# A change to a kernel

A Trainium2 kernel in Tile. Each change is traced through the code before it is run; then its result is given, and at the end why.

## The inputs

From the reference program:

~~~python
D_MODEL = 1024
BATCH = 1
SEQ = 1024
DEPTH = 1
GRID_W = 64
CTX_LEN = 256
GLA_HEADS = 4
GLA_DK = D_MODEL // 2
GLA_DV = D_MODEL
GLA_HK = GLA_DK // GLA_HEADS
GLA_HV = GLA_DV // GLA_HEADS
GLA_RANK = 16
GLA_GATE_NORM = 16.0
GLA_CHUNK = 64
CONV_CH = D_MODEL
CONV_K = 3
N_EXPERTS = 16
EC_CAPACITY = 2
D_EXPERT = 2 * D_MODEL
N_MOD = 6
EPS = 1e-6
P_IN = 2 * GLA_DK + 2 * GLA_DV + 2 * GLA_RANK + 3 * CONV_CH + 2 * D_MODEL
kernel_name = "hybrid_gla_shortconv_ecmoe_dit"
_drawn_inputs = setup_inputs
def setup_inputs(seed: int = 0) -> dict:
    key = jax.random.key(seed)
    ks = jax.random.split(key, 21)
    D = D_MODEL
    def nrm(k, shape, s):
        return jax.random.normal(k, shape, jnp.float32) * s
    return {
        "x": nrm(ks[0], (BATCH, SEQ, D), 1.0),
        "c": nrm(ks[1], (BATCH, D), 1.0),
        "ctx": nrm(ks[2], (BATCH, CTX_LEN, D), 1.0),
        "c_ctx": nrm(ks[3], (D,), 1.0),
        "w_ada": nrm(ks[4], (DEPTH, D, N_MOD * D), 0.5 * D ** -0.5),
        "b_ada": nrm(ks[5], (DEPTH, N_MOD * D), 0.01),
        "norm1_g": 1.0 + nrm(ks[6], (DEPTH, D), 0.05),
        "norm2_g": 1.0 + nrm(ks[7], (DEPTH, D), 0.05),
        "w_in": nrm(ks[8], (DEPTH, D, P_IN), D ** -0.5),
        "gla_w_a_up": nrm(ks[9], (DEPTH, 2, GLA_RANK, GLA_DK), GLA_RANK ** -0.5),
        "gla_b_a": nrm(ks[10], (DEPTH, 2, GLA_DK), 0.1),
        "gla_norm_g": 1.0 + nrm(ks[11], (DEPTH, GLA_HV), 0.05),
        "gla_w_o": nrm(ks[12], (DEPTH, GLA_DV, D), GLA_DV ** -0.5),
        "conv_w": nrm(ks[13], (DEPTH, CONV_K, CONV_CH), CONV_K ** -0.5),
        "conv_w_out": nrm(ks[14], (DEPTH, CONV_CH, D), CONV_CH ** -0.5),
        "merge_w_out": nrm(ks[15], (DEPTH, D, D), D ** -0.5),
        "router_w": nrm(ks[16], (DEPTH, D, N_EXPERTS), D ** -0.5),
        "exp_w_gate": nrm(ks[17], (DEPTH, N_EXPERTS, D, D_EXPERT), D ** -0.5),
        "exp_w_up": nrm(ks[18], (DEPTH, N_EXPERTS, D, D_EXPERT), D ** -0.5),
        "exp_w_down": nrm(ks[19], (DEPTH, N_EXPERTS, D_EXPERT, D), D_EXPERT ** -0.5),
        "final_g": 1.0 + nrm(ks[20], (D,), 0.05),
    }
def setup_inputs(seed=0):
    import zlib
    import numpy as np
    out = dict(_drawn_inputs(seed))
    spreads = {}
    factors = {'ctx': 5.584,
     'c_ctx': 8.0,
     'b_ada': 5.036,
     'norm2_g': 4.853,
     'gla_w_a_up': 2.853,
     'gla_b_a': 8.0,
     'gla_norm_g': 8.0}
    for name, (base, spread) in spreads.items():
        noise = np.random.default_rng([zlib.crc32(name.encode()), seed]).standard_normal(out[name].shape)
        drawn = base * np.exp(spread * noise) if base else spread * noise
        out[name] = __import__('jax').numpy.asarray(drawn.astype(out[name].dtype))
    for name, factor in factors.items():
        out[name] = (out[name] * factor).astype(out[name].dtype)
    return out
~~~

## The kernel

This version passes the check below. Parts that the changes do not touch are left out, as marked.

~~~python
from contextlib import ExitStack
import concourse.bass as bass
import concourse.tile as tile
from concourse import mybir
from concourse.masks import make_identity
from concourse._compat import with_exitstack
F32 = mybir.dt.float32
F32R = mybir.dt.float32r
I32 = mybir.dt.int32
U32 = mybir.dt.uint32
U8 = mybir.dt.uint8
BF16 = mybir.dt.bfloat16
AF = mybir.ActivationFunctionType
OP = mybir.AluOpType
AX = mybir.AxisListType
D = 1024
N = 1024
NCTX = 256
KT = 8
H = 4
DK = 128
DV = 256
C = 128
NCH = N // C
NE = 16
CAP = 128
DE = 2048
EPS = 1e-6
O_Q, O_K, O_V, O_G, O_LR, O_U, O_BG, O_CG, O_RG, O_RC = 0, 512, 1024, 2048, 3072, 3104, 4128, 5152, 6176, 7200
@with_exitstack
def block_kernel(ctx: ExitStack, tc, x, c, cx, c_ctx, w_ada, b_ada, norm1_g, norm2_g, w_in, w_a_up, b_a,
# ... lines 32 to 34 left out
    V, S, G, T = nc.vector, nc.scalar, nc.gpsimd, nc.tensor
# ... lines 36 to 39 left out
    def open_pool(name, side="left", bufs=1):
        cm = tc.tile_pool(name=name, bufs=bufs, side=side, reuse_waits="tile")
        return cm, cm.__enter__()
    def close(cm):
        cm.__exit__(None, None, None)
    dram = ctx.enter_context(tc.tile_pool(name="dram", bufs=1, space=bass.MemoryType.DRAM))
    psum = ctx.enter_context(tc.tile_pool(name="psum", bufs=8, space=bass.MemoryType.PSUM))
    const = ctx.enter_context(tc.tile_pool(name="const", bufs=1))
    small = ctx.enter_context(tc.tile_pool(name="small", bufs=2))
    xpool = ctx.enter_context(tc.tile_pool(name="xp", bufs=8))
    wp, wts = open_pool("wts")
    def X(name, dt=F32R):
        return xpool.tile([128, 2048], dt, name=name, tag="X", bufs=8)
    def ps(name="ps"):
        return psum.tile([128, 512], F32, name=name, tag="ps")
    def split(hi, lo, src):
        S.copy(hi, src)
        V.tensor_sub(lo, src, hi.bitcast(F32))
    def mm3(p, a, b, first, last):
        T.matmul(p, a[0], b[0], start=first, stop=False)
        T.matmul(p, a[0], b[1], start=False, stop=False)
        T.matmul(p, a[1], b[0], start=False, stop=last)
    def drain(gen, n=None):
        i = 0
        while n is None or i < n:
            try:
                next(gen)
            except StopIteration:
                return True
            i += 1
        return False
    class Stream:
        def __init__(self, units, load, halve, ahead_load, ahead_split):
            self.u, self.load, self.halve = units, load, halve
            self.al, self.asp = ahead_load, ahead_split
            self.nl = self.ns = self.nu = 0
            self.raw, self.out = {}, {}
        def fill(self, n=None):
            while self.nl < min(len(self.u), self.ns + (n or (self.al(self.ns) if callable(self.al) else self.al))):
                self.raw[self.nl] = self.load(self.u[self.nl])
                self.nl += 1
        def get(self, ahead=None):
            i = self.nu
            self.nu += 1
            want = min(len(self.u), i + 1 + (self.asp if ahead is None else ahead))
            while self.ns < want:
                self.fill()
                self.out[self.ns] = self.halve(self.u[self.ns], self.raw.pop(self.ns))
                self.ns += 1
                self.fill()
            return self.out.pop(i)
    WRAW, WHL = 3, 3
    def w_load(u):
        src, nk, cols, scale = u
        raw = wts.tile([128, 1024], F32, name="wraw", tag="wraw", bufs=WRAW)
        nc.sync.dma_start(raw.rearrange("p (k c) -> p k c", k=nk), src.rearrange("(k p) c -> p k c", p=128))
        return raw
    def w_halve(u, raw):
        src, nk, cols, scale = u
# ... lines 99 to 101 left out
        hi = wts.tile([128, 1024], F32R, name="whi", tag="whi", bufs=WHL)
        lo = wts.tile([128, 1024], F32R, name="wlo", tag="wlo", bufs=WHL)
# ... lines 104 to 115 left out
    units = []
    def uz(src, scale=None):
        units.append((src, 8, 128, scale))
    def um(src):
        units.append((src[0:512], 4, 256, None))
        units.append((src[512:1024], 4, 256, None))
# ... lines 122 to 143 left out
    def get_m():
        a, b = ws.get(2), ws.get(2)
        return lambda k: (a if k < 4 else b)(k % 4)
    mhalf = const.tile([128, 8], F32, name="mhalf")
    V.memset(mhalf, -0.5)
    def rstd_of(dst, ssq, n, cols, eng=None):
        a = small.tile([128, cols], F32, name="rs_a", tag="rs_a", bufs=4)
        r = small.tile([128, cols], F32, name="rs_r", tag="rs_r", bufs=4)
        t = small.tile([128, cols], F32, name="rs_t", tag="rs_t", bufs=4)
        eng = eng or V
        eng.tensor_scalar(a, ssq, 1.0 / n, EPS, op0=OP.mult, op1=OP.add)
        G.tensor_tensor(r, a, mhalf[:, :cols], op=OP.pow)
        eng.tensor_mul(t, r, r)
        eng.tensor_mul(t, t, a)
        eng.tensor_scalar(t, t, -0.5, 1.5, op0=OP.mult, op1=OP.add)
        eng.tensor_mul(dst, r, t)
    ident = const.tile([128, 128], F32, name="ident")
    make_identity(nc, ident)
    ones = const.tile([128, 128], F32, name="ones")
    V.memset(ones, 1.0)
    jm = small.tile([128, 2, 128], I32, name="jm", bufs=1)
    G.iota(jm, pattern=[[0, 2], [1, 128]], base=0, channel_multiplier=-1)
    maskf = const.tile([128, 256], U8, name="maskf")
    maskb = const.tile([128, 256], U8, name="maskb")
    V.tensor_scalar(maskf, jm.rearrange("p a b -> p (a b)"), 0, None, op0=OP.is_ge)
    V.tensor_scalar(maskb, jm.rearrange("p a b -> p (a b)"), 0, None, op0=OP.is_le)
    vrow = small.tile([128, 128], F32, name="vrow", bufs=1)
    V.memset(vrow, 0.0)
    r0 = 0
    VO = {}
# ... lines 174 to 186 left out
    vec = const.tile([128, 128], F32, name="vec")
    V.tensor_copy(vec, vps[:, :128])
    def vcol(nm, i=0, n=1):
        return vec[:, VO[nm] + i:VO[nm] + i + n]
    cS = const.tile([128, 2, KT], F32, name="cS")
    sg_ = small.tile([128, 2 * KT], F32, name="sg_")
    S.activation(sg_, vec[:, 0:16], AF.Exp, scale=-1.0)
    V.tensor_scalar(sg_, sg_, 1.0, None, op0=OP.add)
# ... lines 195 to 199 left out
    GB = 15
    def g4(name, dt=F32):
        return gw.tile([128, N], dt, name=name, tag="g4", bufs=GB)
    def g2(name, dt=F32):
        return gw.tile([128, 512], dt, name=name, tag="g2", bufs=4)
    q4 = g4
    def load_into(xt, src, t):
        nc.sync.dma_start(xt, src[t * 128:(t + 1) * 128, :])
        return xt
    def load_rows(src, t0, n):
        return [load_into(q4("xt"), src, t0 + t) for t in range(n)]
    def norm_rows(xs):
        for xt in xs:
            sq = gw.tile([128, D], BF16, name="sq", tag="g2", bufs=4)
            ssq = small.tile([128, 1], F32, name="ssq_h", tag="ssq_h")
            S.activation(sq, xt, AF.Square, accum_out=ssq)
            rs = small.tile([128, 1], F32, name="rs_h", tag="rs_h")
            rstd_of(rs, ssq, D, 1)
            V.tensor_scalar(xt, xt, rs, None, op0=OP.mult)
    def transposed(xs, k, p, o):
        for t, xt in enumerate(xs):
            T.transpose(p[:, o + t * 128:o + (t + 1) * 128], xt[:, k * 128:(k + 1) * 128], ident)
    def modulated(p, k, cond, hi, lo):
        w = hi.shape[1]
        y = g2("yt")
        g, b = G1[:, k, cond:cond + 1], mod[:, k, cond:cond + 1]
        if k % 2:
            V.tensor_scalar(y[:, :w], p, g, b, op0=OP.mult, op1=OP.add)
        else:
            S.activation(y[:, :w], p, AF.Identity, bias=b, scale=g)
        split(hi, lo, y[:, :w])
    xc = load_rows(cx, 0, 2)
    pairs = []
    def load_pair():
        j = len(pairs)
        t = X("adaw", F32)
        t3 = t.rearrange("p (k c) -> p k c", k=8)
        for b in range(2):
            nc.sync.dma_start(t3[:, :, b * 128:(b + 1) * 128],
                              w_ada[:, b * D + j * 128:b * D + (j + 1) * 128].rearrange("(k p) c -> p k c", p=128))
        pairs.append(t3)
    load_pair()
    lrraw = hpool.tile([128, KT, 32], F32, name="lrraw")
# ... lines 243 to 251 left out
    smask = gpool.tile([128, N + 1], BF16, name="smask")
    G.memset(smask, 1.0)
    G.memset(smask[:, 0:N + 1:C], 0.0)
    AFZ = [gpool.tile([128, 256], F32, name=f"az{d}") for d in range(2)]
    for d in range(2):
        G.memset(AFZ[d], 0.0)
    mod = const.tile([128, 16, 2], F32, name="mod")
    G1 = const.tile([128, KT, 2], F32, name="G1")
    cS32 = hpool.tile([128, KT, 32], F32, name="cS32")
    G.memset(cS32, 0.0)
    V.tensor_copy(cS32[:, :, 0:2], cS.rearrange("p a k -> p k a"))
    def ada_mm(j):
        p = ps()
        for k in range(KT):
            q = 32 * (k % 4)
            T.matmul(p[q:q + 32, :256], cS32[:, k], pairs[j][:, k], start=(k < 4), stop=(k >= 4))
        a = hpool.tile([128, 256], F32, name="ada", tag="ada", bufs=2)
        V.tensor_copy(a, p[:, :256])
        return a
    def ada_cols(j, a):
        p = ps()
        for b in range(2):
            T.transpose(p[:, b * 128:(b + 1) * 128], a[:, b * 128:(b + 1) * 128], ident)
        t = small.tile([128, 2, 2], F32, name="adat", tag="adat")
        V.tensor_reduce(t, p[:, :256].rearrange("p (b q c) -> p b c q", b=2, q=4)[:, :, 0:2, :], axis=AX.X, op=OP.add)
        V.tensor_tensor(mod[:, j:16:8, :], t, vec[:, VO["b_ada"] + j:VO["b_ada"] + 16:8, None].to_broadcast([128, 2, 2]),
                        op=OP.add)
        V.tensor_scalar(G1[:, j, :], mod[:, 8 + j, :], 1.0, vcol("g1", j), op0=OP.add, op1=OP.mult)
    def split_lr():
        for t, eng in ((lrh, 0), (lrl, 1)):
            t4 = t.rearrange("p (k a c) -> p k a c", k=8, a=4)
            if eng == 0:
                for k in range(KT):
                    S.copy(t4[:, k], lrraw[:, k, None, :].to_broadcast([128, 4, 32]))
            else:
                h4 = lrh.rearrange("p (k a c) -> p k a c", k=8, a=4)
                for k in range(KT):
                    V.tensor_tensor(t4[:, k], lrraw[:, k, None, :].to_broadcast([128, 4, 32]), h4[:, k].bitcast(F32),
                                    op=OP.subtract)
    hcX = [(q4("hch", F32R), q4("hcl", F32R)) for g in range(2)]
    hcT = [tuple(a[:, (k % 4) * 256:(k % 4 + 1) * 256] for a in hcX[k // 4]) for k in range(KT)]
    def ctx_in(k):
        p = ps()
        transposed(xc, k, p, 0)
        modulated(p[:, :NCTX], k, 1, *hcT[k])
# ... lines 297 to 302 left out
    wa = gpool.tile([96, 2, 512], F32R, name="wa")
# ... lines 304 to 311 left out
    for j in range(KT):
# ... lines 313 to 331 left out
        if j + 1 < KT:
            ctx_in(j + 1)
    def lr_out(p, w, dst):
        S.copy(dst[0:32], p[0:32, :w])
        S.copy(dst[64:96], p[64:96, :w])
        th = g2("lr_t", F32R)
        S.copy(th[32:64, :w], p[32:64, :w])
        V.tensor_sub(dst[32:64], p[32:64, :w], th[32:64, :w].bitcast(F32))
    def low_rank(src, w, dst):
        p = ps()
        for k in range(KT):
            mm3(p[:, :w], (lrh[:, k * 128:(k + 1) * 128], lrl[:, k * 128:(k + 1) * 128]), src(k), k == 0, k == KT - 1)
        lr_out(p, w, dst)
    def decay_mm(lr, d, h, p):
        T.matmul(p, wa[:, d, h * 128:(h + 1) * 128], lr, start=True, stop=True)
    def decay_in(a, m, p, d, h):
        bcol = vcol("b_a", 4 * d + h)
        S.activation(a, p, AF.Abs, bias=bcol)
        V.tensor_scalar(m, p, bcol, 0.0, op0=OP.add, op1=OP.min)
    def after(e):
        o1 = small.tile([128, 1], F32, name="o1", tag="o1")
        V.tensor_scalar(o1, e[:, 0:1], 0.0, 1.0, op0=OP.mult, op1=OP.add)
        return o1
    def scan(out, m, mk, d):
        if d == 0:
            V.tensor_tensor_scan(out, mk, m, 0.0, op0=OP.mult, op1=OP.add)
        else:
            V.tensor_tensor_scan(out[:, ::-1], mk[:, ::-1], m[:, ::-1], 0.0, op0=OP.mult, op1=OP.add)
    lrc = hpool.tile([96, NCTX], F32R, name="lrc")
    SCX = gpool.tile([128, 2, H, DV], F32, name="SCX")
# ... lines 362 to 364 left out
    def ctx_decay():
# ... lines 366 to 387 left out
        for d in range(2):
            last = NCTX - 1 if d == 0 else 0
            bl = small.tile([128, H], F32, name="bl", tag="bl")
# ... lines 391 to 399 left out
    def value_out(t, vc):
        for hf in range(2):
            (S.copy if hf else V.tensor_copy)(vc[:, hf * 512:(hf + 1) * 512], pv[t][hf])
        return vc
# ... lines 404 to 408 left out
    def hs(k, a, b):
        o = (k % 2) * 1024
        return hX[k // 2][0][:, o + a:o + b], hX[k // 2][1][:, o + a:o + b]
    def latent_half(xs, f):
        for k in range(KT):
            p = ps()
            transposed(xs, k, p, 0)
            modulated(p, k, 0, *hs(k, f * 512, (f + 1) * 512))
            yield
# ... lines 418 to 446 left out
    lrx = gpool.tile([96, N], F32R, name="lrx")
# ... lines 448 to 453 left out
    def tokens(p, w, t2):
        for b in range(2):
            t = 2 * t2 + b
            for k in range(KT):
                mm3(p[:, b * 256:(b + 1) * 256], hs(k, t * 128, (t + 1) * 128), w(k), k == 0, k == KT - 1)
    def value_block(wv, vt, t2):
        p = ps()
        tokens(p, wv, t2)
        S.copy(vt[t2 // 2][:, (t2 % 2) * 512:(t2 % 2 + 1) * 512], p)
# ... lines 463 to 471 left out
    og_d = dram.tile([8, 128, N], F32, name="og_d")
    sig_d = dram.tile([2, 8, 128, N], F32, name="sig_d")
    MID, LAST = (C // 2 - 1, C // 2), (C - 1, 0)
    def head_decay(h, E, RC, S0):
# ... lines 476 to 487 left out
        for d in range(2):
# ... lines 489 to 495 left out
            r = small.tile([128, NCH + 1], F32, name="rc", tag=f"rc{d}")
# ... lines 497 to 514 left out
    def head_start(h, RC, S0):
        for d in range(2):
            r = RC[d]
            s0 = gw.tile([128, DV], F32, name="s0", tag="sf" if d == 0 else "s0b", bufs=4 if d == 0 else 1)
            V.tensor_scalar(s0, SCX[:, d, h, :], r[:, NCH:], None, op0=OP.mult)
            S0.append(s0)
    def head_core(h, E, RC, S0, vtile, o, ssq):
        qin, kin = [E[0][0], E[1][0]], [E[0][1], E[1][1]]
        def decay_keys(d):
            kd = g4("kd")
            c0 = 0 if d == 0 else 1
            kd3, ki3 = kd.rearrange("p (c s) -> p c s", s=C), kin[d].rearrange("p (c s) -> p c s", s=C)
            V.tensor_tensor(kd3[:, c0:c0 + NCH - 1], ki3[:, c0:c0 + NCH - 1],
                            RC[d][:, c0:c0 + NCH - 1, None].to_broadcast([128, NCH - 1, C]), op=OP.mult)
            return kd
        def to_tokens(kd, kt, lo_, hi_):
            p = ps()
            for c_ in range(lo_, hi_):
                T.transpose(p[:, (c_ % 4) * 128:(c_ % 4 + 1) * 128], kd[:, c_ * 128:(c_ + 1) * 128], ident)
            S.copy(kt[:, lo_ * 128:hi_ * 128], p[:, (lo_ % 4) * 128:(lo_ % 4 + hi_ - lo_) * 128])
        def outer(kt, c_, p):
            T.matmul(p, kt[:, c_ * 128:(c_ + 1) * 128], vtile(c_), start=True, stop=True)
        def update(d, c_, p, s_in, s_out):
            V.scalar_tensor_tensor(s_out, s_in, RC[d][:, c_:c_ + 1], p, op0=OP.mult, op1=OP.add)
# ... lines 539 to 546 left out
        SB = [sb_[c_ // 4][:, (c_ % 4) * 256:(c_ % 4 + 1) * 256] for c_ in range(NCH - 1)] + [S0[1]]
# ... lines 548 to 559 left out
        SF = [S0[0]]
        def scores(j2):
            pa = ps()
            for d in range(2):
                for j in range(2):
                    c_ = 2 * j2 + j
                    T.matmul(pa[:, (2 * d + j) * 128:(2 * d + j + 1) * 128], kin[d][:, c_ * 128:(c_ + 1) * 128],
                             qin[d][:, c_ * 128:(c_ + 1) * 128], start=True, stop=True)
            for d in range(2):
                V.copy_predicated(AFZ[d], maskf if d == 0 else maskb, pa[:, d * 256:(d + 1) * 256])
            A = gw.tile([128, 256], F32, name="A", tag="A", bufs=2)
            V.tensor_add(A, AFZ[0], AFZ[1])
            return A
        def forward(j2):
            p = ps()
            cs = [c_ for c_ in (2 * j2, 2 * j2 + 1) if c_ < NCH - 1]
            for i, c_ in enumerate(cs):
                outer(ktf, c_, p[:, i * 256:(i + 1) * 256])
            for i, c_ in enumerate(cs):
                sn = gw.tile([128, DV], F32, name="sf", tag="sf", bufs=4)
                update(0, c_, p[:, i * 256:(i + 1) * 256], SF[c_], sn)
                SF.append(sn)
        A = scores(0)
        yield
        forward(0)
        for j2 in range(4):
# ... lines 586 to 596 left out
            for j in range(2):
                sq = gw.tile([128, DV], BF16, name="sqo", tag="sqo", bufs=1)
# ... lines 599 to 601 left out
            A = An
        yield
    def gate_block(which, j, f, w):
        p = ps()
        for k in range(KT):
            mm3(p, w(k), hs(k, f * 512, (f + 1) * 512), k == 0, k == KT - 1)
            if k == 3:
                yield
        sgm = g2("sgm")
        S.activation(sgm, p, AF.Sigmoid)
        nc.gpsimd.dma_start(sig_d[which, j, :, f * 512:(f + 1) * 512], sgm)
        yield
    def gates(h):
        for j in range(4):
            w = ws.get()
            for f in range(2):
                yield from gate_block(0 if h < 2 else 1, 4 * (h % 2) + j, f, w)
    def og_store(h, o, f):
        for j in range(2):
            p = ps()
            for t in range(4):
                T.transpose(p[:, t * 128:(t + 1) * 128], o[f][:, t * 256 + j * 128:t * 256 + (j + 1) * 128], ident)
            st = g2("ogs")
            S.copy(st, p)
            nc.gpsimd.dma_start(og_d[2 * h + j, :, f * 512:(f + 1) * 512], st)
    late = []
    for h in range(H):
# ... lines 629 to 661 left out
        ssq = small.tile([128, NCH], F32, name="ssq_o", tag="ssq_o")
# ... lines 663 to 668 left out
        rs = small.tile([128, NCH], F32, name="rs_o", tag="rs_o")
# ... lines 670 to 683 left out
        late.append(lambda h=h, o=o: og_store(h, o, 1))
# ... lines 685 to 689 left out
    def Y(name):
        return ypool.tile([128, 2048], F32R, name=name, tag="Y", bufs=8)
    def t2_(name):
        return cpool.tile([128, 512], F32, name=name, tag="t2", bufs=11)
    mod_d = dram.tile([4, D], F32, name="mod_d")
    onr = cpool.tile([128, 2], F32R, name="onr")
    V.tensor_copy(onr, ones[:, 0:2])
    def later_modulation():
        for i in range(8):
            acc = t2_("acc")
            c0 = 2 * D + i * 512
            for kk in range(4):
                raw = cpool.tile([128, 2, 512], F32, name="raw2", tag="raw2", bufs=1)
# ... lines 703 to 710 left out
            brow = cpool.tile([1, 512], F32, name="brow", tag="brow", bufs=1)
            nc.gpsimd.dma_start(brow, b_ada[:, c0:c0 + 512])
            ph = cpool.tile([128, 2, 512], F32, name="raw2", tag="raw2", bufs=1)
# ... lines 714 to 720 left out
    def cv(k, f):
        return cvT[k // 4][f][0][:, (k % 4) * 512:(k % 4 + 1) * 512], cvT[k // 4][f][1][:, (k % 4) * 512:(k % 4 + 1) * 512]
# ... lines 723 to 750 left out
    P_d = dram.tile([8, 128, N], F32, name="P_d")
    ogX = [[None, None], [None, None]]
    def og_load():
        for f in range(2):
            for g in range(2):
                hi, lo = X("ogh"), X("ogl")
                ogX[g][f] = (hi, lo)
                for k in range(4):
                    t = t2_("ogl")
                    nc.gpsimd.dma_start(t, og_d[4 * g + k, :, f * 512:(f + 1) * 512])
                    split(hi[:, k * 512:(k + 1) * 512], lo[:, k * 512:(k + 1) * 512], t)
                    yield
    def og(k, f):
        return ogX[k // 4][f][0][:, (k % 4) * 512:(k % 4 + 1) * 512], ogX[k // 4][f][1][:, (k % 4) * 512:(k % 4 + 1) * 512]
# ... lines 765 to 777 left out
    gt1 = cpool.tile([128, D], F32, name="gt1", tag="raw2", bufs=1)
    mgF = [[(Y("mgh"), Y("mgl")) for g in range(2)] for f in range(2)]
    mgX = [[mgF[f][g] for f in range(2)] for g in range(2)]
    def mg(k, t):
        f, o_ = t // 4, (k % 4) * 512 + (t % 4) * 128
        return mgX[k // 4][f][0][:, o_:o_ + 128], mgX[k // 4][f][1][:, o_:o_ + 128]
    MW = {}
    def merge_weights(nb):
        for kk in range(2):
            hi, lo = X("mwh"), X("mwl")
            MW[nb, kk] = (hi, lo)
            for q in range(2):
                raw = wts.tile([128, 2, 512], F32, name="wraw", tag="wraw", bufs=WRAW)
                r_ = kk * 512 + q * 256
                nc.sync.dma_start(raw, merge_w_out[r_:r_ + 256, nb * 512:(nb + 1) * 512].rearrange("(k p) c -> p k c", p=128))
                V.tensor_tensor(raw, raw, gt1[:, None, nb * 512:(nb + 1) * 512].to_broadcast([128, 2, 512]), op=OP.mult)
                split(hi[:, q * 1024:(q + 1) * 1024], lo[:, q * 1024:(q + 1) * 1024], raw.rearrange("p a b -> p (a b)"))
                yield
    for f in range(2):
# ... lines 797 to 799 left out
        for j in range(8):
            w = ws.get()
            sgm, pt = t2_("sgl"), t2_("pt")
            nc.gpsimd.dma_start(sgm, sig_d[0, j, :, f * 512:(f + 1) * 512])
            nc.gpsimd.dma_start(pt, P_d[j, :, f * 512:(f + 1) * 512])
            p = ps()
            for k in range(KT):
# ... lines 807 to 810 left out
            split(hi[:, (j % 4) * 512:(j % 4 + 1) * 512], lo[:, (j % 4) * 512:(j % 4 + 1) * 512], sgm)
            if f == 1 and j >= 3:
                drain(mw0, 1)
    mw1 = merge_weights(1)
    drain(mw1)
    close(cp)
    close(wp)
    ER1 = 3
    RING = ER1 + 8
    er1, er1p = open_pool("er1")
    eunits = []
    for e in range(NE):
        for nb in range(4):
            for src in (w_gate, w_up):
                for kk in range(2):
                    eunits.append(src[e, kk * 512:(kk + 1) * 512, nb * 512:(nb + 1) * 512])
        for n2 in range(2):
            for kk in range(4):
                eunits.append(w_down[e, kk * 512:(kk + 1) * 512, n2 * 512:(n2 + 1) * 512])
    cnt = [0]
    def ring():
        i = cnt[0]
        cnt[0] += 1
        if i % RING < ER1:
            return er1p.tile([128, 2048], F32, name="eraw", tag="eraw", bufs=ER1)
        return ypool.tile([128, 2048], F32, name="eraw2", tag="Y", bufs=8)
    xs = []
    TAIL = 4
    def e_load(src, raw=None):
        t = es.nl - len(eunits) + TAIL
        if 0 <= t < 4:
            xt = ring()
            nc.sync.dma_start(xt.rearrange("p (a c) -> p a c", a=2),
                              x1_d[t * 256:(t + 1) * 256, :].rearrange("(a p) c -> p a c", p=128))
            xs.extend([xt[:, :D], xt[:, D:]])
        if raw is None:
            raw = ring()
        nc.sync.dma_start(raw.rearrange("p (k c) -> p k c", k=4), src.rearrange("(k p) c -> p k c", p=128))
        return raw
    def e_halve(u, raw):
        hi, lo = X("ewh"), X("ewl")
        if es.ns < 4:
            S.activation(hi, raw, AF.Copy, scale=one_t)
            for q in range(4):
                q = slice(q * 512, (q + 1) * 512)
                if es.ns < 2:
                    G.tensor_sub(lo[:, q], raw[:, q], hi[:, q].bitcast(F32))
                else:
                    V.scalar_tensor_tensor(lo[:, q], raw[:, q], one_g, hi[:, q].bitcast(F32), op0=OP.mult, op1=OP.subtract)
        elif es.ns >= len(eunits) - 8:
            for q in range(4):
                q = slice(q * 512, (q + 1) * 512)
                split(hi[:, q], lo[:, q], raw[:, q])
        else:
            split(hi, lo, raw)
        return lambda k: (hi[:, k * 512:(k + 1) * 512], lo[:, k * 512:(k + 1) * 512])
    es = Stream(eunits, e_load, e_halve, lambda ns: RING + max(0, min(len(SIDE), SIDE[-1] + 1 - ns)), 2)
    SIDE = (4, 5)
    def side():
        return sp.tile([128, 2048], F32, name="side", tag="side", bufs=2)
    def e_first(*idx):
        for i in idx:
            es.raw[i] = e_load(eunits[i], side() if i in SIDE else None)
    rpc, rp = open_pool("rp", "right")
    spc, sp = open_pool("sp", "right")
    mp, mpool = open_pool("mp", "right")
    jr = mpool.tile([128, 128], I32, name="jr", tag="sq2", bufs=1)
    G.iota(jr, pattern=[[1, 128]], base=0, channel_multiplier=-1)
    oneb = rp.tile([128, 128], BF16, name="oneb")
    V.memset(oneb, 1.0)
    trib = rp.tile([128, 128], BF16, name="trib")
    V.tensor_scalar(trib, jr, 0, -1.0, op0=OP.is_le, op1=OP.mult)
    seg = rp.tile([128, 256], BF16, name="seg")
    V.memset(seg, 1.0)
    V.memset(seg[:, 0:256:8], 0.0)
    iot = mpool.tile([128, 128], I32, name="iot", tag="sq2", bufs=1)
    G.iota(iot, pattern=[[1, 128]], base=1, channel_multiplier=0)
    slots = rp.tile([128, 128], F32, name="slots")
    V.tensor_copy(slots, iot)
    pay = rp.tile([128, NE, 8, 5], BF16, name="pay")
    iop = mpool.tile([128, 2, NE, 8], I32, name="iop", tag="sq2", bufs=1)
# ... lines 892 to 895 left out
    x1_d = dram.tile([N, D], F32, name="x1_d")
    h2_d = dram.tile([N, D], F32, name="h2_d")
    mrow = mpool.tile([24, 128], F32, name="mrow", tag="x1T", bufs=1)
    nc.gpsimd.dma_start(mrow[0:16], mod_d[1:3, :].rearrange("a (r q) -> (a r) q", q=128))
    nc.gpsimd.dma_start(mrow[16:24], final_g.rearrange("(r q) -> r q", q=128))
    wr = rp.tile([128, KT, NE], F32, name="wr")
    nc.gpsimd.dma_start(wr, router_w.rearrange("(k p) e -> p k e", p=128))
    xh = [None] * 8
    def x_load(*ts):
        a = ts[0] * 128
        if len(ts) == 2:
            t2 = side().rearrange("p (a c) -> p a c", a=2)
            nc.sync.dma_start(t2, x[a:a + 256, :].rearrange("(a p) c -> p a c", p=128))
            xh[ts[0]], xh[ts[1]] = t2[:, 0], t2[:, 1]
        else:
            xh[ts[0]] = mpool.tile([128, D], F32, name="x1", tag="x1", bufs=1)
            nc.sync.dma_start(xh[ts[0]], x[a:a + 128, :])
    x_load(0, 1)
    x_load(2, 3)
    wr2 = rp.tile([128, KT, 32], F32, name="wr2")
    G.memset(wr2, 0.0)
    br = rp.tile([128, NE], F32, name="br")
    AF_ = rp.tile([128, NE, 8], F32, name="aff")
    GROUPS = ((0, 1, 2, 3), (4, 5), (6,), (7,))
    afp = [mpool.tile([128, 32 * len(g)], F32, name=f"afp{i}") for i, g in enumerate(GROUPS)]
    for a in afp:
        G.memset(a, 0.0)
    mc = rp.tile([128, 24], F32, name="mc")
    g2c = rp.tile([128, KT], F32, name="g2c")
    def router_weights():
        p = ps()
        T.transpose(p[:, :24], mrow, ident[:24, :24])
        V.tensor_copy(mc, p[:, :24])
        V.scalar_tensor_tensor(g2c, mc[:, 8:16], 1.0, vcol("g2", 0, 8), op0=OP.add, op1=OP.mult)
        V.tensor_tensor(wr2[:, :, :NE], wr, g2c[:, :, None].to_broadcast([128, KT, NE]), op=OP.mult)
        shb = mpool.tile([128, KT, 128], F32, name="shb", tag="h2", bufs=2)
        V.tensor_copy(shb, mc[:, 0:8, None].to_broadcast([128, KT, 128]))
        yield
        p = ps()
        for k in range(KT):
            T.matmul(p[:, :NE], shb[:, k], wr[:, k], start=(k == 0), stop=(k == KT - 1))
        V.tensor_copy(br, p[:, :NE])
        yield
    done = set()
    def finish_tile(t, xt):
        nc.gpsimd.dma_start(x1_d[t * 128:(t + 1) * 128, :], xt)
        sq = mpool.tile([128, D], BF16, name="sq2", tag="sq2", bufs=1)
        ssq = small.tile([128, 1], F32, name="ssq2", tag="ssq2")
        S.activation(sq, xt, AF.Square, accum_out=ssq)
        rs = small.tile([128, 1], F32, name="rs2", tag="rs2", bufs=4)
        rstd_of(rs, ssq, D, 1)
        h2 = mpool.tile([128, D], F32, name="h2", tag="h2", bufs=2)
        S.activation(h2, xt, AF.Copy, scale=rs)
        nc.gpsimd.dma_start(h2_d[t * 128:(t + 1) * 128, :], h2)
        yield
        xT = mpool.tile([128, D], F32, name="x1T", tag="x1T", bufs=1)
        for g in range(2):
            pt = ps()
            for k in range(4):
                kk = 4 * g + k
                T.transpose(pt[:, k * 128:(k + 1) * 128], xt[:, kk * 128:(kk + 1) * 128], ident)
            (S.copy if g or t < 7 else V.tensor_copy)(xT[:, g * 512:(g + 1) * 512], pt)
        yield
        pl = ps()
        for k in range(KT):
            q = 32 * (k % 4)
            T.matmul(pl[q:q + 32, :128], wr2[:, k], xT[:, k * 128:(k + 1) * 128], start=(k < 4), stop=(k >= 4))
        la = mpool.tile([128, 128], F32, name="la", tag="la", bufs=2)
        S.copy(la, pl[:, :128])
        yield
        pl = ps()
        T.transpose(pl[:, :128], la, ident)
        lg = small.tile([128, NE], F32, name="lg", tag="lg")
        V.tensor_reduce(lg, pl[:, :128].rearrange("p (g c) -> p c g", g=4)[:, :NE], axis=AX.X, op=OP.add)
        V.scalar_tensor_tensor(lg, lg, rs, br, op0=OP.mult, op1=OP.add)
        mx = small.tile([128, 1], F32, name="mx", tag="mx")
        V.tensor_reduce(mx, lg, axis=AX.X, op=OP.max, negate=True)
        sm = small.tile([128, 1], F32, name="sm", tag="sm")
        S.activation(lg, lg, AF.Exp, bias=mx, accum_out=sm)
# ... lines 975 to 978 left out
        V.tensor_scalar(af, lg, sm, None, op0=OP.mult)
# ... lines 980 to 984 left out
    def cleaned(v, h, tag, end=None):
        n, w = v.shape
        while h:
            o = mpool.tile([n, w], F32, name="bt", tag=(tag if h > 1 else end) or tag, bufs=2)
            vv, oo = (a.rearrange("p (n two h) -> p n two h", two=2, h=h) for a in (v, o))
            V.tensor_tensor(oo[:, :, 0], vv[:, :, 0], vv[:, :, 1], op=OP.max)
            V.tensor_tensor(oo[:, :, 1], vv[:, :, 0], vv[:, :, 1], op=OP.min)
            v, h = o, h // 2
            yield
        return v
    def merged(a, b, tag, end=None):
        n, w = a.shape
        m = min(2 * w, CAP)
        o = mpool.tile([n, m], F32, name="bt", tag=tag, bufs=2)
        V.tensor_tensor(o[:, :w], a, b[:, ::-1], op=OP.max)
        if m > w:
            V.tensor_tensor(o[:, w:], a, b[:, ::-1], op=OP.min)
        yield
        return (yield from cleaned(o, w // 2, tag, end))
    def group_sorted(i):
        w = afp[i].shape[1]
        a = mpool.tile([128, w], F32, name="sa", tag="sa", bufs=1)
        V.transpose(a, afp[i])
        v = mpool.tile([128, w], F32, name="sv", tag="sv", bufs=1)
# ... lines 1009 to 1014 left out
        for n in (64, 32):
            b = mpool.tile([n, v.shape[1]], F32, name="sb", tag="sb", bufs=1)
# ... lines 1017 to 1021 left out
    def sorter_groups():
        for i, g in enumerate(GROUPS):
            while not set(g) <= done:
                yield
            su[i] = yield from group_sorted(i)
    def sorter_all():
        for i in range(1, len(GROUPS) - 1):
            while i not in su:
                yield
            su["all"] = yield from merged(su["all"] if "all" in su else su[0], su[i], "s")
    one_t = rp.tile([128, 1], F32, name="one_t")
    sg_, sa_ = sorter_groups(), sorter_all()
    rw = router_weights()
    pend = []
    def step(n=7):
        for g in pend[:]:
            if drain(g, 1):
                pend.remove(g)
        for _ in range(n):
            drain(sg_, 1)
            drain(sa_, 1)
    def merge_half(t, nb):
        p = ps()
        for k in range(KT):
            hi, lo = MW[nb, k // 4]
            q = slice((k % 4) * 512, (k % 4 + 1) * 512)
            mm3(p, mg(k, t), (hi[:, q], lo[:, q]), k == 0, k == KT - 1)
            if k == 3:
                step()
        xx = xh[t][:, nb * 512:(nb + 1) * 512]
        V.tensor_tensor(xx, p, xx, op=OP.add)
        if nb == 1:
            pend.append(finish_tile(t, xh[t]))
        step()
    for t in range(4):
        merge_half(t, 0)
    x_load(4)
    e_first(0, 1, 2)
    for t in range(4):
        merge_half(t, 1)
        if t < 2:
            drain(rw, 1)
    x_load(5, 6)
    x_load(7)
    e_first(3, 4, 6, 7, 8)
    for t in range(4, 8):
        merge_half(t, 0)
        merge_half(t, 1)
    while pend:
        step(4)
    while not drain(sg_, 1):
        drain(sa_, 1)
    drain(sa_)
    tmin = mpool.tile([NE, CAP], F32, name="tmin", tag="x1T", bufs=1)
    V.tensor_tensor(tmin, su["all"][:NE], su[len(GROUPS) - 1][:NE, ::-1], op=OP.max)
    tcol = mpool.tile([NE, 1], F32, name="tcol")
    V.tensor_reduce(tcol, tmin, axis=AX.X, op=OP.min)
    V.tensor_copy(tmin, tcol[:, 0:1].to_broadcast([NE, CAP]))
    tp = ps()
    T.transpose(tp[:, :NE], tmin, ident[:NE, :NE])
    sel = mpool.tile([128, 2, NE, 8], BF16, name="sel")
    cum = mpool.tile([128, 2, NE, 8], BF16, name="cum")
# ... lines 1084 to 1087 left out
    V.tensor_tensor_scan(cum.rearrange(flat), seg, sel.rearrange(flat), 0.0, op0=OP.mult, op1=OP.add)
    pp = ps()
    T.matmul(pp[:, :256], trib, sel.rearrange(flat), start=True, stop=False)
    T.matmul(pp[:, :256], oneb, cum.rearrange(flat), start=False, stop=False)
    T.matmul(pp[:, 128:256], oneb, cum[:, 0, :, 7:8].to_broadcast([128, NE, 8]), start=False, stop=True)
    slot = rp.tile([128, NE, 8], F32, name="slot")
    sl2 = mpool.tile([128, 128], F32, name="sl2", tag="sq2", bufs=1)
# ... lines 1095 to 1102 left out
    V.tensor_copy(pay[:, :, :, 4], AF_)
    close(mp)
    e_first(9, 10, 11, 12, 5)
    es.nl = 13
    es.fill()
    epc, ep = open_pool("ep", "right")
    def gather(e):
        oh = ep.tile([128, 8, CAP], BF16, name="oh", tag="oh", bufs=1)
        V.tensor_tensor(oh, slots[:, None, :].to_broadcast([128, 8, CAP]), slot[:, e, :, None].to_broadcast([128, 8, CAP]),
                        op=OP.is_equal)
        p = ps()
        for t in range(8):
            T.matmul(p[:, :5], oh[:, t], pay[:, e, t], start=(t == 0), stop=(t == 7))
        ig = small.tile([128, 2], F32, name="ig", tag="ig", bufs=3)
        V.tensor_reduce(ig[:, 0:1], p[:, 0:2], axis=AX.X, op=OP.add)
        V.tensor_reduce(ig[:, 1:2], p[:, 2:5], axis=AX.X, op=OP.add)
        idc = small.tile([128, 1], U32, name="idc", tag="idc", bufs=3)
        V.tensor_copy(idc, ig[:, 0:1])
        xe = ep.tile([128, D], F32, name="xe", tag="xe", bufs=1)
        nc.gpsimd.indirect_dma_start(out=xe, out_offset=None, in_=h2_d[:, :],
                                     in_offset=bass.IndirectOffsetOnAxis(ap=idc[:, :1], axis=0))
        return idc, xe, ig[:, 1:2], ig[:, 0:1]
    def expert_in(xe):
        hi = ep.tile([128, D], F32R, name="xeh", tag="xeh", bufs=1)
        lo = ep.tile([128, D], F32R, name="xel", tag="xel", bufs=1)
        for g in range(2):
            pt = ps()
            for k in range(4):
                kk = 4 * g + k
                T.transpose(pt[:, k * 128:(k + 1) * 128], xe[:, kk * 128:(kk + 1) * 128], ident)
            y = ep.tile([128, 512], F32, name="xey", tag="sge", bufs=2)
            for k in range(4):
                q = slice(k * 128, (k + 1) * 128)
                S.activation(y[:, q], pt[:, q], AF.Identity, bias=mc[:, 4 * g + k:4 * g + k + 1],
                             scale=g2c[:, 4 * g + k:4 * g + k + 1])
            split(hi[:, g * 512:(g + 1) * 512], lo[:, g * 512:(g + 1) * 512], y)
        return lambda k: (hi[:, k * 128:(k + 1) * 128], lo[:, k * 128:(k + 1) * 128])
    nxt = gather(0)
    one_g = rp.tile([128, 1], F32, name="one_g")
    V.tensor_scalar(one_g, nxt[3], 0.0, 1.0, op0=OP.mult, op1=OP.add)
    gt2 = ep.tile([128, D], F32, name="gt2")
    xe_ = expert_in(nxt[1])
    for e in range(NE):
# ... lines 1146 to 1151 left out
        def hidden_T(nb, sg):
            if nb == 0:
                hdX.extend(sp.tile([128, 2048], F32R, name=f"hd{i}", tag="side", bufs=2) for i in range(2))
            hi, lo = (a[:, nb * 512:(nb + 1) * 512] for a in hdX)
            pt = ps()
            for k in range(4):
                T.transpose(pt[:, k * 128:(k + 1) * 128], sg[:, k * 128:(k + 1) * 128], ident)
            split(hi, lo, pt)
            hd[nb] = (hi, lo)
        prev = None
        for nb in range(4):
            pg, pu = ps(), ps()
            for p in (pg, pu):
                for kk in range(2):
                    w = es.get()
                    for k in range(4):
                        K = 4 * kk + k
                        mm3(p, xT(K), w(k), K == 0, K == KT - 1)
                if p is pg and prev is not None:
                    hidden_T(*prev)
            sg = ep.tile([128, 512], F32, name="sge", tag="sge", bufs=2)
            S.activation(sg, pg, AF.Silu)
            V.tensor_tensor(sg, pu, sg, op=OP.mult)
            if e == 0 and nb == 0:
                nc.gpsimd.dma_start(gt2, mod_d[3:4, :].to_broadcast([128, D]))
            prev = (nb, sg)
        ye = ep.tile([128, D], F32, name="ye", tag="ye", bufs=1)
        if e == NE - 1:
            it = ep.tile([128, N], I32, name="it", tag="xe", bufs=1)
            G.iota(it, pattern=[[1, N]], base=0, channel_multiplier=0)
            oT = ep.tile([128, N], F32R, name="oT", tag="xel", bufs=1)
            V.tensor_scalar(oT, it, nxt[3], None, op0=OP.is_equal)
            fg = ep.tile([128, D], F32, name="fg", tag="xeh", bufs=1)
            def spread(n):
                p = ps()
                for k in range(4):
                    dg = ep.tile([128, 128], F32, name="dg", tag="oh", bufs=1)
                    S.activation(dg, ident, AF.Copy, scale=mc[:, 16 + 4 * n + k:17 + 4 * n + k])
                    T.matmul(p[:, k * 128:(k + 1) * 128], ones, dg, start=True, stop=True)
                S.copy(fg[:, n * 512:(n + 1) * 512], p)
            ssq = small.tile([128, 8, 2], F32, name="ssq3", bufs=1)
            yeX = X("yeX")
            def add_last(t, n):
                p = ps()
                st = oT[:, t * 128:(t + 1) * 128]
                if n == 0:
                    T.matmul(p, st, yeX[:, 0:512], start=True, stop=False)
                    T.matmul(p, st, yeX[:, 512:1024], start=False, stop=True)
                else:
                    T.matmul(p, st.bitcast(F32), ye[:, 512:1024], start=True, stop=True)
                xx = xs[t][:, n * 512:(n + 1) * 512]
                V.tensor_tensor(xx, p, xx, op=OP.add)
                sq = ep.tile([128, 512], F32, name="sq4", tag="sge", bufs=2)
                S.activation(sq, xx, AF.Square, accum_out=ssq[:, t, n:n + 1])
        for n2 in range(2):
            p = ps()
            for kk in range(4):
                w = es.get()
                if n2 == 0 and kk == 2:
                    hidden_T(*prev)
                if n2 == 0 and kk < 2 and e == NE - 1:
                    spread(kk)
                for k in range(4):
                    K = 4 * kk + k
                    q = slice(k * 128, (k + 1) * 128)
                    mm3(p, (hd[kk][0][:, q], hd[kk][1][:, q]), w(k), K == 0, K == 15)
                if e == NE - 1 and n2 == 1 and kk < 3:
                    for t in range(3 * kk, min(8, 3 * kk + 3)):
                        add_last(t, 0)
            if n2 == 0 and e + 1 < NE:
                xe_ = expert_in(nxt[1])
            V.scalar_tensor_tensor(ye[:, n2 * 512:(n2 + 1) * 512], p, gate,
                                   gt2[:, n2 * 512:(n2 + 1) * 512], op0=OP.mult, op1=OP.mult)
            if e == NE - 1 and n2 == 0:
                split(yeX[:, 0:512], yeX[:, 512:1024], ye[:, 0:512])
        if e < NE - 1:
            nc.gpsimd.indirect_dma_start(out=x1_d[:, :], out_offset=bass.IndirectOffsetOnAxis(ap=idc[:, :1], axis=0),
                                         in_=ye, in_offset=None, compute_op=OP.add)
    def last_rows(g):
        n = len(g)
        rs = small.tile([128, 3], F32, name="rs3", tag="rs3", bufs=4)
        sq = small.tile([128, 3], F32, name="sq3", tag="sq3", bufs=4)
        G.tensor_add(sq[:, :n], ssq[:, g[0]:g[0] + n, 0], ssq[:, g[0]:g[0] + n, 1])
        rstd_of(rs[:, :n], sq[:, :n], D, n, G)
        for i, t in enumerate(g):
            V.scalar_tensor_tensor(xs[t], xs[t], rs[:, i:i + 1], fg, op0=OP.mult, op1=OP.mult)
            nc.sync.dma_start(out[t * 128:(t + 1) * 128, :], xs[t])
    groups = ((0,), (1, 2), (3, 4), (5, 6, 7))
# ... lines 1240 to 1244 left out
    last_rows(groups[-1])
    close(epc)
    close(spc)
    close(rpc)
    close(yp)
    close(er1)
_INS = ["x", "c", "ctx", "c_ctx", "w_ada", "b_ada", "norm1_g", "norm2_g", "w_in", "gla_w_a_up", "gla_b_a",
        "gla_norm_g", "gla_w_o", "conv_w", "conv_w_out", "merge_w_out", "router_w",
        "exp_w_gate", "exp_w_up", "exp_w_down", "final_g"]
def kernel(**inputs):
    import numpy as _np
# ... lines 1256 to 1259 left out
    for name in _INS:
        a = _np.ascontiguousarray(inputs[name])
        arrays[f"in_{name}_dram"] = a
        args.append(nc.dram_tensor(f"in_{name}_dram", a.shape, mybir.dt.from_np(a.dtype), kind="ExternalInput").ap())
    o = nc.dram_tensor("out_0_dram", (1, N, D), F32, kind="ExternalOutput").ap()
# ... lines 1265 to 1269 left out
~~~

## The check

Each version is built for the chip and then run in the instruction-level simulator with its race detector on. The run must end, and the outputs must be finite and agree with the reference within bounds. A version can fail by a data race, a semaphore race, a deadlock, NaN or inf, wrong values, a read of memory that it has not written, or a refusal by the build. The simulator fills memory that was never written with NaN and refuses most reads of bytes that still belong to an earlier tile. Tile gives a tile its slot at its first write; tiles of one tag take their slots in the order in which the code first writes them, while other ready work may be reordered; a deadlock over slots is found when the kernel is built.

## Change 1, to the kernel above

~~~diff
--- before.py
+++ after.py
@@ -48,8 +48,11 @@
     small = ctx.enter_context(tc.tile_pool(name="small", bufs=2))
     xpool = ctx.enter_context(tc.tile_pool(name="xp", bufs=8))
     wp, wts = open_pool("wts")
+    nx = [0]
     def X(name, dt=F32R):
-        return xpool.tile([128, 2048], dt, name=name, tag="X", bufs=8)
+        i = nx[0] % 8
+        nx[0] += 1
+        return xpool.tile([128, 2048], dt, name=name, tag="X" if i < 6 else "X2", bufs=6 if i < 6 else 2)
     def ps(name="ps"):
         return psum.tile([128, 512], F32, name=name, tag="ps")
     def split(hi, lo, src):
@@ -816,7 +819,7 @@
     close(cp)
     close(wp)
     ER1 = 3
-    RING = ER1 + 8
+    RING = ER1 + 8 + 1 + 2
     er1, er1p = open_pool("er1")
     eunits = []
     for e in range(NE):
@@ -831,8 +834,13 @@
     def ring():
         i = cnt[0]
         cnt[0] += 1
-        if i % RING < ER1:
+        i %= RING
+        if i < ER1:
             return er1p.tile([128, 2048], F32, name="eraw", tag="eraw", bufs=ER1)
+        if i == ER1 + 8:
+            return er2p.tile([128, 2048], F32, name="eraw3", tag="eraw3", bufs=1)
+        if i > ER1 + 8:
+            return xpool.tile([128, 2048], F32, name="eraw4", tag="X2", bufs=2)
         return ypool.tile([128, 2048], F32, name="eraw2", tag="Y", bufs=8)
     xs = []
     TAIL = 4
@@ -848,8 +856,8 @@
         nc.sync.dma_start(raw.rearrange("p (k c) -> p k c", k=4), src.rearrange("(k p) c -> p k c", p=128))
         return raw
     def e_halve(u, raw):
-        hi, lo = X("ewh"), X("ewl")
-        if es.ns < 4:
+        hi, lo = (xpool.tile([128, 2048], F32R, name=n, tag="X", bufs=6) for n in ("ewh", "ewl"))
+        if es.ns < 3:
             S.activation(hi, raw, AF.Copy, scale=one_t)
             for q in range(4):
                 q = slice(q * 512, (q + 1) * 512)
@@ -865,7 +873,7 @@
             split(hi, lo, raw)
         return lambda k: (hi[:, k * 512:(k + 1) * 512], lo[:, k * 512:(k + 1) * 512])
     es = Stream(eunits, e_load, e_halve, lambda ns: RING + max(0, min(len(SIDE), SIDE[-1] + 1 - ns)), 2)
-    SIDE = (4, 5)
+    SIDE = (6, 7)
     def side():
         return sp.tile([128, 2048], F32, name="side", tag="side", bufs=2)
     def e_first(*idx):
@@ -880,7 +888,7 @@
     V.memset(oneb, 1.0)
     trib = rp.tile([128, 128], BF16, name="trib")
     V.tensor_scalar(trib, jr, 0, -1.0, op0=OP.is_le, op1=OP.mult)
-    seg = rp.tile([128, 256], BF16, name="seg")
+    seg = mpool.tile([128, 256], BF16, name="seg")
     V.memset(seg, 1.0)
     V.memset(seg[:, 0:256:8], 0.0)
     iot = mpool.tile([128, 128], I32, name="iot", tag="sq2", bufs=1)
@@ -895,10 +903,10 @@
         V.tensor_copy(pay[:, :, :, i], iop[:, i])
     x1_d = dram.tile([N, D], F32, name="x1_d")
     h2_d = dram.tile([N, D], F32, name="h2_d")
-    mrow = mpool.tile([24, 128], F32, name="mrow", tag="x1T", bufs=1)
-    nc.gpsimd.dma_start(mrow[0:16], mod_d[1:3, :].rearrange("a (r q) -> (a r) q", q=128))
-    nc.gpsimd.dma_start(mrow[16:24], final_g.rearrange("(r q) -> r q", q=128))
-    wr = rp.tile([128, KT, NE], F32, name="wr")
+    mrow = mpool.tile([32, 128], F32, name="mrow", tag="x1T", bufs=1)
+    nc.gpsimd.dma_start(mrow[0:24], mod_d[1:4, :].rearrange("a (r q) -> (a r) q", q=128))
+    nc.gpsimd.dma_start(mrow[24:32], final_g.rearrange("(r q) -> r q", q=128))
+    wr = mpool.tile([128, KT, NE], F32, name="wr")
     nc.gpsimd.dma_start(wr, router_w.rearrange("(k p) e -> p k e", p=128))
     xh = [None] * 8
     def x_load(*ts):
@@ -912,7 +920,7 @@
             nc.sync.dma_start(xh[ts[0]], x[a:a + 128, :])
     x_load(0, 1)
     x_load(2, 3)
-    wr2 = rp.tile([128, KT, 32], F32, name="wr2")
+    wr2 = mpool.tile([128, KT, 32], F32, name="wr2")
     G.memset(wr2, 0.0)
     br = rp.tile([128, NE], F32, name="br")
     AF_ = rp.tile([128, NE, 8], F32, name="aff")
@@ -920,16 +928,17 @@
     afp = [mpool.tile([128, 32 * len(g)], F32, name=f"afp{i}") for i, g in enumerate(GROUPS)]
     for a in afp:
         G.memset(a, 0.0)
-    mc = rp.tile([128, 24], F32, name="mc")
+    mc = rp.tile([128, 32], F32, name="mc")
     g2c = rp.tile([128, KT], F32, name="g2c")
     def router_weights():
         p = ps()
-        T.transpose(p[:, :24], mrow, ident[:24, :24])
-        V.tensor_copy(mc, p[:, :24])
+        T.transpose(p[:, :32], mrow, ident[:32, :32])
+        V.tensor_copy(mc, p[:, :32])
         V.scalar_tensor_tensor(g2c, mc[:, 8:16], 1.0, vcol("g2", 0, 8), op0=OP.add, op1=OP.mult)
         V.tensor_tensor(wr2[:, :, :NE], wr, g2c[:, :, None].to_broadcast([128, KT, NE]), op=OP.mult)
         shb = mpool.tile([128, KT, 128], F32, name="shb", tag="h2", bufs=2)
         V.tensor_copy(shb, mc[:, 0:8, None].to_broadcast([128, KT, 128]))
+        yield
         yield
         p = ps()
         for k in range(KT):
@@ -955,6 +964,7 @@
                 kk = 4 * g + k
                 T.transpose(pt[:, k * 128:(k + 1) * 128], xt[:, kk * 128:(kk + 1) * 128], ident)
             (S.copy if g or t < 7 else V.tensor_copy)(xT[:, g * 512:(g + 1) * 512], pt)
+        yield
         yield
         pl = ps()
         for k in range(KT):
@@ -1033,7 +1043,7 @@
     sg_, sa_ = sorter_groups(), sorter_all()
     rw = router_weights()
     pend = []
-    def step(n=7):
+    def step(n=4):
         for g in pend[:]:
             if drain(g, 1):
                 pend.remove(g)
@@ -1046,7 +1056,7 @@
             hi, lo = MW[nb, k // 4]
             q = slice((k % 4) * 512, (k % 4 + 1) * 512)
             mm3(p, mg(k, t), (hi[:, q], lo[:, q]), k == 0, k == KT - 1)
-            if k == 3:
+            if k in (1, 3, 5):
                 step()
         xx = xh[t][:, nb * 512:(nb + 1) * 512]
         V.tensor_tensor(xx, p, xx, op=OP.add)
@@ -1059,11 +1069,12 @@
     e_first(0, 1, 2)
     for t in range(4):
         merge_half(t, 1)
-        if t < 2:
+        if t == 0:
             drain(rw, 1)
+            pend.append(rw)
     x_load(5, 6)
     x_load(7)
-    e_first(3, 4, 6, 7, 8)
+    e_first(3, 6, 4, 5, 8)
     for t in range(4, 8):
         merge_half(t, 0)
         merge_half(t, 1)
@@ -1102,8 +1113,9 @@
     V.tensor_tensor(AF_, AF_, pay[:, :, :, 3], op=OP.subtract)
     V.tensor_copy(pay[:, :, :, 4], AF_)
     close(mp)
-    e_first(9, 10, 11, 12, 5)
-    es.nl = 13
+    er2c, er2p = open_pool("er2", "right")
+    e_first(9, 10, 11, 12, 13, 14, 15, 7)
+    es.nl = 16
     es.fill()
     epc, ep = open_pool("ep", "right")
     def gather(e):
@@ -1141,6 +1153,14 @@
     one_g = rp.tile([128, 1], F32, name="one_g")
     V.tensor_scalar(one_g, nxt[3], 0.0, 1.0, op0=OP.mult, op1=OP.add)
     gt2 = ep.tile([128, D], F32, name="gt2")
+    def spread(dst, c0, n):
+        p = ps()
+        dg = ep.tile([128, 4, 128], F32, name="dg", tag="oh", bufs=1)
+        for k in range(4):
+            S.activation(dg[:, k], ident, AF.Copy, scale=mc[:, c0 + 4 * n + k:c0 + 4 * n + k + 1])
+        for k in range(4):
+            T.matmul(p[:, k * 128:(k + 1) * 128], ones, dg[:, k], start=True, stop=True)
+        S.copy(dst[:, n * 512:(n + 1) * 512], p)
     xe_ = expert_in(nxt[1])
     for e in range(NE):
         idc, gate = nxt[0], nxt[2]
@@ -1172,25 +1192,18 @@
             sg = ep.tile([128, 512], F32, name="sge", tag="sge", bufs=2)
             S.activation(sg, pg, AF.Silu)
             V.tensor_tensor(sg, pu, sg, op=OP.mult)
-            if e == 0 and nb == 0:
-                nc.gpsimd.dma_start(gt2, mod_d[3:4, :].to_broadcast([128, D]))
+            if e == 0 and nb < 2:
+                spread(gt2, 16, nb)
             prev = (nb, sg)
-        ye = ep.tile([128, D], F32, name="ye", tag="ye", bufs=1)
+        ye = ep.tile([128, D], F32, name="ye", tag="xe", bufs=1)
         if e == NE - 1:
             it = ep.tile([128, N], I32, name="it", tag="xe", bufs=1)
             G.iota(it, pattern=[[1, N]], base=0, channel_multiplier=0)
             oT = ep.tile([128, N], F32R, name="oT", tag="xel", bufs=1)
             V.tensor_scalar(oT, it, nxt[3], None, op0=OP.is_equal)
             fg = ep.tile([128, D], F32, name="fg", tag="xeh", bufs=1)
-            def spread(n):
-                p = ps()
-                for k in range(4):
-                    dg = ep.tile([128, 128], F32, name="dg", tag="oh", bufs=1)
-                    S.activation(dg, ident, AF.Copy, scale=mc[:, 16 + 4 * n + k:17 + 4 * n + k])
-                    T.matmul(p[:, k * 128:(k + 1) * 128], ones, dg, start=True, stop=True)
-                S.copy(fg[:, n * 512:(n + 1) * 512], p)
             ssq = small.tile([128, 8, 2], F32, name="ssq3", bufs=1)
-            yeX = X("yeX")
+            yeX = xpool.tile([128, 2048], F32R, name="yeX", tag="X", bufs=6)
             def add_last(t, n):
                 p = ps()
                 st = oT[:, t * 128:(t + 1) * 128]
@@ -1210,7 +1223,7 @@
                 if n2 == 0 and kk == 2:
                     hidden_T(*prev)
                 if n2 == 0 and kk < 2 and e == NE - 1:
-                    spread(kk)
+                    spread(fg, 24, kk)
                 for k in range(4):
                     K = 4 * kk + k
                     q = slice(k * 128, (k + 1) * 128)
@@ -1244,6 +1257,7 @@
             last_rows(groups[i - 1])
     last_rows(groups[-1])
     close(epc)
+    close(er2c)
     close(spc)
     close(rpc)
     close(yp)
~~~

### Trace

1. Hunks in order.
 - `X`: eight-slot tag "X" becomes "X" (6) plus "X2" (2), chosen by call count.
 - `RING` goes from 11 to 14, and `ring()` gains er2 (1 slot) and X2 (2 slots).
 - `e_halve` uses "X" with 6 slots, and the gated branch covers `es.ns < 3`. `SIDE = (6, 7)`.
 - `seg`, `wr`, `wr2` move from rp to mpool. `mrow` and `mc` widen to 32.
 - `router_weights` and `finish_tile` gain a yield each. `step(n=4)` is called at k 1, 3, 5. `rw` goes into `pend`.
 - `e_first` orders change, `es.nl = 16`, and er2 is opened on the right.
 - `spread` moves out and also builds gt2. `ye` takes tag "xe". `yeX` is an "X" tile. er2 is closed.

2. Does the 6+2 split lose a slot the old pool had? Eight consecutive `X` calls always cover six "X" and two "X2", 64 KiB as before. The printed groups retire in call order: og_load makes f=0's four tiles, then f=1's; `mw0` replaces the first four during f == 1, j >= 3, and `mw1` the rest. Calls for hX and other hidden tiles are not printed, so their retirement order cannot be checked. In these printed groups no older pair stays alive while a younger one of its tag retires.

3. Expert X slots: three pairs with look-ahead 2. `get(i)` halves up to unit i+2, so units i, i+1, i+2 are live. Get(0) halves 0, 1, 2 into six slots once MW is read. Get(5) halves 7, which takes unit 4's pair, whose `mm3` calls come earlier in the code. The middle trips repeat this.

4. The end: yeX is a seventh claimant. After n2=0 of e=15 (unit 379 consumed, 381 halved), `split(yeX...)` takes 379's first slot. Get(380) then halves 382: hi takes 379's second slot, lo waits for 380's first. Do the 380 matmuls wait on 382? They need hd, unit 380 and a PSUM slot only. Unit 383 likewise waits for 380 and 381. Unit 381's matmuls follow add_last(0..2), whose PSUM tiles need Vector adds that do not depend on 383. The graph has no cycle, and other ready work may go ahead of the write that lacks a slot.

5. Ring counts. `e_first(0, 1, 2)` takes counts 0-2 (er1). `e_first(3, 6, 4, 5, 8)` takes 3-6 for units 3, 4, 5, 8, with 6 in side. The last call takes 7-10 for 9-12, 11 for 13 (er2), 12 and 13 for 14 and 15 (X2), with 7 in side. All sixteen units 0..15 have raw tiles. `es.nl = 16` agrees with the limit 0 + 14 + 2, so `fill()` loads nothing. After unit 0 is halved the limit is 17 and unit 16 is count 14, position 0, unit 0's slot. Units 3, 4, 5, 8 need four Y slots, which are the four f=0 mg tiles read by rows 0-3. er2p exists before unit 13, and X2 frees after the last merge.

6. Around units 6 and 7 the allowance shrinks: ns=7 gives 7+14+1=22, ns=8 gives 22. No load follows the halving of unit 7, and ns=6 to 7 also leaves 22. The two side units therefore add no ring claim.

7. Side slots (2). First writes: x(0,1), x(2,3), x(5,6), unit 6, unit 7, hd0, hd1. `hidden_T(0)` first runs after pg of nb=1, that is after get(5), which has halved through unit 7. Both side raws are therefore read earlier in code than hd's first writes. Unit 7 is the last unit for which it still holds, and it holds.

8. Does the deeper look-ahead read x1_d too early? Expert 14 ends with get(359): ns=362, nl=376. The x1 loads go with units 380..383, first at ns=367, which is during e=15 after the scatter of e=14 in code. The tracked DRAM tile orders them. Their eight ring tiles occupy eight distinct positions of fourteen, so the permanent xs never need one another's slots.

9. Router order. At t=0, finish_tile(0) runs its first part, then `drain(rw, 1)` writes mc, g2c, wr2, shb. In t=1: k=1 runs finish 0's xT and rw's empty yield; k=3 runs finish 0's empty yield and rw's br; k=5 runs pl with wr2; the closing step reads br in lg. All writers precede. mrow is read before the first xT takes "x1T". The "h2" order is h2(0), shb, h2(1), and shb is read at k=3 before any tile needs its slot.

10. mc layout: mod_d rows 1, 2, 3 fill 24 rows of mrow and final_g rows 24-31. Hence 0-7 shift, 8-15 scale, 16-23 gt2, 24-31 fg; the last index is 24+4+3 = 31. A [32,128] FP32 transpose with `ident[:32, :32]` has matching shapes.

11. `spread`: dg holds four diagonals, 2048 B, the same as oh. `ones.T @ dg` puts mc[j] on every row. The four matmuls of one bank use disjoint columns and never accumulate, which is safe with `first_mm` clearing bits but not data, as the Trainium skill's PSUM page states. gt2 is filled at nb 0 and 1 of e=0, before the n2 loop reads it.

12. ye in xe's slot: could a slot deadlock follow? `expert_in(nxt[1])` reads xe before the `ye[...]` write of n2=0, and the scatter reads ye before the next expert's end. The gather call sits in omitted lines, but it must precede `expert_in(nxt[1])`. At e=15, `it` is written first, read by oT, then ye is written. First-write order leaves no live overlap.

13. Space after mp closes, in bytes: X and Y 131072, er1 24576, sp 16384, er2 8192. ep: oh 2048, xe/xeh/xel 12288, sge 4096, gt2 4096, total 22528. Sum 202752. rp about 3616, const about 2336, small about 3712 with 32 B rounding. Total 212416, against a limit of about 212,800, or roughly 208 KiB. It fits by some 400 B; const tiles in omitted lines could change that. During mp the moved tiles cancel and only mc grows, by 32 B.

14. Pools nest: er2 opens after mp closes and closes between ep and sp. seg, wr, wr2 have their last reads before `close(mp)`. The sorter still drains to its end; part of group_sorted is omitted, and only the interleaving changed.

15. Gated halving: unit 3 now goes through plain `split`, with no missing operand. one_g is made before the first `get`.

16. No printed line breaks order, values or slots. The riskiest new access is ye in xe's slot, closed by `xe_ = expert_in(nxt[1])` standing before ye's write. The remaining doubts are the narrow space total and unseen X users, the first of which would be a build refusal. A pass is forecast.

Verdict before the run: it passes the check (chance of passing: 75 in 100).

### Result

The version passed the check.

## Why change 1 passed

A near version read memory that it had not written, or went out of bounds:

~~~text
RuntimeError: Attempt to read data for sbuf tensor br_8675 (id: 902) accessed memory that's potentially conflicting with
  - ld_m_4364 (line 205, id: 478)
  - brow_6893 (line 714, id: 709)
~~~

From that version to this one:

~~~diff
--- before.py
+++ after.py
@@ -940,4 +940,5 @@
         V.tensor_copy(shb, mc[:, 0:8, None].to_broadcast([128, KT, 128]))
         yield
+        yield
         p = ps()
         for k in range(KT):
@@ -1069,6 +1070,7 @@
     for t in range(4):
         merge_half(t, 1)
-        if t < 2:
+        if t == 0:
             drain(rw, 1)
+            pend.append(rw)
     x_load(5, 6)
     x_load(7)
~~~

The easiest place to break was `br`, which `router_weights` writes and `finish_tile` reads. In this version the first segment of `rw` runs after `merge_half(0, 1)`, and `pend.append(rw)` then lets `step` advance it.

In `merge_half(1, 1)`:
- k=1 runs tile 0's transposes and the first resumption of `rw`, which stops at the second `yield`.
- k=3 runs tile 0's empty segment and `V.tensor_copy(br, p[:, :NE])`.
- k=5 runs tile 0's router matmuls.
- The closing `step()` runs `V.scalar_tensor_tensor(lg, lg, rs, br, ...)`.

So the write precedes the read in code order, and Tile orders the pair.

The near version advanced `rw` only by `if t < 2: drain(rw, 1)`, whose second call stands after `merge_half(1, 1)`. Tile 0's `lg` was therefore traced before any write of `br`. Its message fits: reading `br_8675` met bytes of `ld_m_4364` and `brow_6893`. The message does not name the reading instruction; tile 0's `lg` is the likely one.

The rule comes from the check's statement: most reads of bytes that still belong to an earlier tile are refused. The kernel before the change had only two steps per half, so tile 0's `lg` came in `merge_half(2, 1)`, after the second drain.

On a chip. No chip run of this version is shown, and a pass in the simulator leaves that open.

The trace in hindsight. The forecast was right. Step 9 decided it: it walked k=1, 3, 5 and the closing step and found `br` written at k=3, before `lg`.



The space total recounts to 202752 + 3616 + 2336 + 3712 = 212416 bytes, about 400 below a limit of about 212,800. The build settles the doubt left in step 13 about const tiles in omitted lines. The run also settles, for the simulator, the unseen `X` users of step 2 and the gather call of step 12, which rested on left-out lines. Step 16 called `ye` in xe's slot the riskiest access; the near run shows that the order of `br` was the more delicate one.

To carry over. When a change adds more `step` calls per half, recount which call runs each generator's segment, and check that every tile shared between two generators is written in an earlier segment than its first read.
